# A change to a kernel

A Trainium2 kernel in Tile for eight cores. Each change is traced through the code before it is run; then its result is given, and at the end why.

## The inputs

From the reference program:

~~~python
D_MODEL = 2048
BATCH = 1
SEQ = 256
DEPTH = 2
CHUNK = 64
QBLOCK = 128
N_MIXERS = 2
N_SB_LAYERS = (DEPTH + 1) // 2
N_ML_LAYERS = DEPTH // 2
EPS = 1e-6
SB_HEADS = 16
SB_HEAD_DIM = D_MODEL // SB_HEADS
SB_WIDTH = SB_HEADS * SB_HEAD_DIM
ML_HEADS = 8
ML_QK_DIM = (D_MODEL // 2) // ML_HEADS
ML_V_DIM = D_MODEL // ML_HEADS
ML_QK_WIDTH = ML_HEADS * ML_QK_DIM
ML_V_WIDTH = ML_HEADS * ML_V_DIM
ML_IN_WIDTH = 2 * ML_QK_WIDTH + 2 * ML_V_WIDTH + 2 * ML_HEADS
N_GROUPS = 4
EXPERTS_PER_GROUP = 8
N_EXPERTS = N_GROUPS * EXPERTS_PER_GROUP
TOP_K = 2
EXPERT_FF = D_MODEL // 8
kernel_name = "hybrid_stickbreaking_mlstm_hmoe"
_drawn_inputs = setup_float32
def setup_float32(seed: int = 0) -> dict:
    key = jax.random.key(0)
    ks = jax.random.split(key, 20)
    f32 = jnp.float32
    nrm = lambda k, shape, scale: jax.random.normal(k, shape, f32) * scale
    x = nrm(ks[0], (BATCH, SEQ, D_MODEL), 1.0)
    norm_mix = 1.0 + nrm(ks[1], (DEPTH, D_MODEL), 0.01)
    norm_ffn = 1.0 + nrm(ks[2], (DEPTH, D_MODEL), 0.01)
    norm_final = 1.0 + nrm(ks[3], (D_MODEL,), 0.01)
    sb_w_in = nrm(ks[4], (N_SB_LAYERS, D_MODEL, 3 * SB_WIDTH), D_MODEL ** -0.5)
    sb_w_out = nrm(ks[5], (N_SB_LAYERS, SB_WIDTH, D_MODEL), SB_WIDTH ** -0.5)
    ml_w_in = nrm(ks[6], (N_ML_LAYERS, D_MODEL, ML_IN_WIDTH), D_MODEL ** -0.5)
    ml_b_i = nrm(ks[7], (N_ML_LAYERS, ML_HEADS), 0.1)
    ml_b_f = jnp.linspace(3.0, 6.0, ML_HEADS, dtype=f32)[None, :] + nrm(ks[8], (N_ML_LAYERS, ML_HEADS), 0.1)
    ml_g_head = 1.0 + nrm(ks[9], (N_ML_LAYERS, ML_V_WIDTH), 0.01)
    ml_w_out = nrm(ks[10], (N_ML_LAYERS, ML_V_WIDTH, D_MODEL), ML_V_WIDTH ** -0.5)
    moe_w_group = nrm(ks[11], (DEPTH, D_MODEL, N_GROUPS), D_MODEL ** -0.5)
    moe_b_group = nrm(ks[12], (DEPTH, N_GROUPS), 0.01)
    moe_w_expert = nrm(ks[13], (DEPTH, D_MODEL, N_EXPERTS), D_MODEL ** -0.5)
    moe_b_expert = nrm(ks[14], (DEPTH, N_EXPERTS), 0.01)
    moe_w1 = nrm(ks[15], (DEPTH, N_EXPERTS, D_MODEL, EXPERT_FF), D_MODEL ** -0.5)
    moe_w3 = nrm(ks[16], (DEPTH, N_EXPERTS, D_MODEL, EXPERT_FF), D_MODEL ** -0.5)
    moe_w2 = nrm(ks[17], (DEPTH, N_EXPERTS, EXPERT_FF, D_MODEL), EXPERT_FF ** -0.5)
    return {"x": x, "norm_mix": norm_mix, "norm_ffn": norm_ffn, "norm_final": norm_final,
            "sb_w_in": sb_w_in, "sb_w_out": sb_w_out,
            "ml_w_in": ml_w_in, "ml_b_i": ml_b_i, "ml_b_f": ml_b_f, "ml_g_head": ml_g_head,
            "ml_w_out": ml_w_out,
            "moe_w_group": moe_w_group, "moe_b_group": moe_b_group,
            "moe_w_expert": moe_w_expert, "moe_b_expert": moe_b_expert,
            "moe_w1": moe_w1, "moe_w3": moe_w3, "moe_w2": moe_w2}
def setup_float32(seed=0):
    import zlib
    import numpy as np
    out = dict(_drawn_inputs(seed))
    spreads = {}
    factors = {'norm_final': 34.599,
     'ml_b_i': 64.0,
     'ml_g_head': 13.208,
     'moe_b_group': 2.768,
     'moe_b_expert': 2.706}
    for name, (base, spread) in spreads.items():
        noise = np.random.default_rng([zlib.crc32(name.encode()), seed]).standard_normal(out[name].shape)
        drawn = base * np.exp(spread * noise) if base else spread * noise
        out[name] = __import__('jax').numpy.asarray(drawn.astype(out[name].dtype))
    for name, factor in factors.items():
        out[name] = (out[name] * factor).astype(out[name].dtype)
    return out
def setup_inputs():
    return {k: jnp.asarray(v).astype(jnp.bfloat16) for k, v in setup_float32(0).items()}
~~~

## The kernel

This version passes the check below. Parts that the changes do not touch are left out, as marked.

~~~python
from concourse import mybir
import concourse.bass as bass
from concourse.libnrt import PhysicalAddress, get_dma_mask_from_physical
BF = mybir.dt.bfloat16
F32 = mybir.dt.float32
I32 = mybir.dt.int32
AF = mybir.ActivationFunctionType
ALU = mybir.AluOpType
AX = mybir.AxisListType
GROUPS = [list(range(8))]
EPS = 1e-6
D = 2048
INFLIGHT = 0.875
CAP = 32
def input_shard_spec():
    c = ("core_a", "core_b", "hbm")
    return {
        "sb_w_out": (None, None, c),
        "ml_w_out": (None, None, c),
        "moe_w1": (None, c, None, None),
        "moe_w3": (None, c, None, None),
        "moe_w2": (None, c, None, None),
        "moe_w_group": (None, c, None),
        "moe_w_expert": (None, c, None),
    }
def kernel(tc, ins, outs):
    nc = tc.nc
    with ExitStack() as es:
        es.enter_context(nc.allow_low_precision(reason="bf16 operands"))
        _body(tc, nc, ins, outs, es)
from contextlib import ExitStack
def _body(tc, nc, ins, outs, es):
# ... lines 33 to 35 left out
    tmp = es.enter_context(tc.sbuf_pool(name="tmp", bufs=1))
# ... lines 37 to 39 left out
    vpid = nc.vector.partition_id()
    def big(dt=F32):
        return pp.tile([128, 512 if dt == F32 else 1024], dt, name="big", tag="big")
    def small(dt=F32):
        return ps.tile([128, 512 if dt == F32 else 1024], dt, name="small", tag="small")
    def exchange(*items):
        with tc.collective(replica_groups=GROUPS, shared_outs=[i[0] for i in items], sems=len(items)) as cc:
            ns = [cc.remote_dma_broadcast_einops(o, i, remote_sem=r, sizes={"p": 16} if "h" in pat else None, **{kind: pat}) for (o, i, kind, pat), r in zip(items, cc.sems)]
            for it, r, n in zip(items, cc.sems, ns):
                cc.wait_inc(r, n, acquire=[it[0]])
    NOSYNC = mybir.DependencyInfo(mybir.DependencyClass.NoSync, mybir.DependencyReason.SCHED_ONLY)
    SYNC = mybir.DependencyInfo(mybir.DependencyClass.Sync, mybir.DependencyReason.DATA)
    LNEXP = "natural_log_exp_and_others"
    def lnexp_after(prev):
        p = nc.scalar.preload_act_table_set(LNEXP)
        if prev is not None:
            tc.add_manual_dep(p.ins, prev.ins.name, NOSYNC, reason="table order")
    chain = []
    def wdma(out, in_, mb=0.25, free=False):
# ... lines 59 to 63 left out
        for o, i in halves:
            d = nc.sync.dma_start(out=o, in_=i)
            left = (INFLIGHT if sum(c[1] for c in chain) > 6 else 1.0) - mb
            if not free:
                for p, pmb in reversed(chain):
                    left -= pmb
                    if left < -0.01:
                        tc.add_manual_dep(d.ins, p.ins.name, SYNC, reason="dma pacing")
                        break
            chain.append((d, mb))
    vec0 = consts.tile([32, 128], BF, name="vec0")
    nc.scalar.dma_start(out=vec0[:], in_=ins["norm_mix"].rearrange("l (j p) -> (l j) p", p=128))
    x_in = ins["x"][0]
    xn = act.tile([128, 2, D], BF, name="xn", tag="xn")
# ... lines 78 to 80 left out
    vecs = consts.tile([64, 128], BF, name="vecs")
# ... lines 82 to 84 left out
    xown = act.tile([128, 2, 256], BF, name="xown")
    wq = wp.tile([128, 16, 768], BF, name="wq", tag="wq")
    wqs = ins["sb_w_in"][0].rearrange("(j p) c -> p j c", p=128)
    for s in range(3):
        for h in range(2):
            wdma(wq[:, 8 * h : 8 * h + 8, 256 * s : 256 * s + 256], wqs[:, 8 * h : 8 * h + 8, bass.ds(spid * 256 + 2048 * s, 256)], 0.5, True)
    gfb = consts.tile([128, 256], BF, name="gfb")
    wo = []
    def load_wo(i):
        w = ins["sb_w_out" if i == 0 else "ml_w_out"][0].rearrange("(j p) c -> p j c", p=128)
        wo.append(wp.tile([128, 16, 256], BF, name=f"wo{i}", tag="wo"))
        for h in range(4):
            wdma(wo[i][:, 4 * h : 4 * h + 4, :], w[:, 4 * h : 4 * h + 4, :])
    def load_moe(l):
        w13 = [wp.tile([128, 4, 4, 512], BF, name=f"w13_{q}") for q in range(4)]
        w2 = [wp.tile([128, 8, 512], BF, name=f"w2_{q}") for q in range(4)]
        for q in range(4):
            for u, nm in enumerate(("moe_w1", "moe_w3")):
                for e in range(4):
                    wdma(
                        w13[q][:, e, :, 256 * u : 256 * u + 256],
                        ins[nm][l, e, 512 * q : 512 * q + 512, :].rearrange("(j p) f -> p j f", p=128),
                    )
        for e in range(4):
            for q in range(4):
                wdma(w2[q][:, 2 * e : 2 * e + 2, :], ins["moe_w2"][l, e, :, 512 * q : 512 * q + 512].rearrange("(a p) d -> p a d", p=128))
        return w13, w2
    wifb = consts.tile([128, 2, 16], BF, name="wifb")
    nc.sync.dma_start(out=wifb[:], in_=ins["ml_w_in"][0][bass.ds(spid * 256, 256), 6144:6160].rearrange("(a p) c -> p a c", p=128))
    row = consts.tile([1, 344], BF, name="row")
    nc.sync.dma_start(out=row[:, 88:344], in_=ins["norm_final"][bass.ds(spid * 256, 256)].rearrange("(o c) -> o c", o=1))
    load_wo(0)
    moe_w = load_moe(0)
    wm = wp.tile([128, 16, 768], BF, name="wm", tag="wq")
    wms = ins["ml_w_in"][0].rearrange("(j p) c -> p j c", p=128)
    for h in range(4):
        hs = slice(4 * h, 4 * h + 4)
        wdma(wm[:, hs, 0:256], wms[:, hs, bass.ds(spid * 128 + spid % 2 * 896, 256)])
    for u in range(2):
        for h in range(4):
            hs = slice(4 * h, 4 * h + 4)
            wdma(wm[:, hs, 256 + 256 * u : 512 + 256 * u], wms[:, hs, bass.ds(spid * 256 + 2048 + 2048 * u, 256)])
    lnexp_after(None)
    identf = consts.tile([128, 128], F32, name="identf")
    nc.gpsimd.memset(identf[:], 0.0)
    nc.gpsimd.affine_select(out=identf[:], in_=identf[:], pattern=[[-1, 128]], compare_op=ALU.not_equal, fill=1.0, base=0, channel_multiplier=1)
    ident = consts.tile([128, 128], BF, name="ident")
    nc.vector.tensor_copy(ident[:], identf[:])
    gT = consts.tile([128, 6, 16], F32, name="gT")
    onesb = consts.tile([128, 128], BF, name="onesb")
    nc.vector.memset(onesb[:], 1.0)
    mbias = consts.tile([128, 128], BF, name="mbias")
    nc.gpsimd.memset(mbias[:], 0.0)
    nc.gpsimd.affine_select(out=mbias[:], in_=mbias[:], pattern=[[1, 128]], compare_op=ALU.is_gt, fill=-1e30, base=0, channel_multiplier=-1)
    uincl = consts.tile([128, 128], F32, name="uincl")
    nc.gpsimd.memset(uincl[:], 1.0)
    nc.gpsimd.affine_select(out=uincl[:], in_=uincl[:], pattern=[[1, 128]], compare_op=ALU.is_ge, fill=0.0, base=0, channel_multiplier=-1)
    nrev = consts.tile([128, 128], F32, name="nrev")
    nc.gpsimd.memset(nrev[:], -1.0)
    nc.gpsimd.affine_select(out=nrev[:], in_=nrev[:], pattern=[[-1, 128]], compare_op=ALU.is_ge, fill=0.0, base=0, channel_multiplier=1)
    epsb = consts.tile([128, 1], F32, name="epsb")
    nc.vector.memset(epsb[:], EPS)
    onesf = consts.tile([128, 128], F32, name="onesf")
    nc.vector.memset(onesf[:], 1.0)
    nonesf = consts.tile([128, 128], F32, name="nonesf")
    nc.vector.memset(nonesf[:], -1.0)
    oneb = consts.tile([128, 1], BF, name="oneb")
    nc.vector.memset(oneb[:], 1.0)
    ustr = consts.tile([128, 128], BF, name="ustr")
    nc.gpsimd.memset(ustr[:], 1.0)
    nc.gpsimd.affine_select(out=ustr[:], in_=ustr[:], pattern=[[1, 128]], compare_op=ALU.is_gt, fill=0.0, base=0, channel_multiplier=-1)
    iota1 = consts.tile([128, 32], BF, name="iota1")
    nc.gpsimd.iota(iota1[:], pattern=[[1, 32]], base=1, channel_multiplier=0, allow_small_or_imprecise_dtypes=True)
    rep = consts.tile([32, 4, 8, 16], BF, name="rep")
    nc.gpsimd.memset(rep[:], 0.0)
    nc.gpsimd.affine_select(out=rep[:], in_=rep[:], pattern=[[-1, 4], [-4, 8], [0, 16]], compare_op=ALU.not_equal, fill=1.0, base=0, channel_multiplier=1)
    sl_i = consts.tile([128, 1], I32, name="sl_i")
    nc.gpsimd.iota(sl_i[:], pattern=[[0, 1]], base=0, channel_multiplier=1)
    nc.vector.tensor_single_scalar(sl_i[:], sl_i[:], 15, op=ALU.bitwise_and)
    sidl = consts.tile([128, 2], F32, name="sidl")
    for h in range(2):
        nc.vector.tensor_scalar(sidl[:, h : h + 1], sl_i[:], 1.0 + 16 * h, None, ALU.add)
    cbias = consts.tile([128, 128], BF, name="cbias")
    nc.gpsimd.memset(cbias[:], 0.0)
    nc.gpsimd.affine_select(out=cbias[:], in_=cbias[:], pattern=[[1, 128]], compare_op=ALU.is_ge, fill=1e30, base=0, channel_multiplier=-1)
    wrb = consts.tile([128, 2, 2, 36], BF, name="wrb")
# ... lines 171 to 178 left out
    rbb = consts.tile([128, 2, 36], BF, name="rbb")
    mlb = consts.tile([128, 2, 8], BF, name="mlb")
    def rstd_of(ssq, n, name):
        v = tmp.tile([128, 2], F32, name="rv")
        nc.scalar.activation(v[:], ssq, AF.Ln, scale=1.0 / n, bias=epsb[:])
        r = act.tile([128, 2], F32, name=name)
        nc.scalar.activation(r[:], v[:], AF.Exp, scale=-0.5)
        return r
    E = mybir.EngineType
    es.enter_context(tc.manual_schedule(engines={E.PE, E.DVE, E.Activation}))
    mm = lambda o, l, r, st=False: nc.tensor.matmul(o, lhsT=l, rhs=r, start=st, stop=True, skip_group_check=True)
    def warm(n, after=None):
        pt = small()
        for i in range(n):
            d = nc.tensor.matmul(pt[:].rearrange("p (a b) -> p a b", a=4), lhsT=ident[:], rhs=onesb[:].unsqueeze(1).to_broadcast([128, 4, 128]), start=True, stop=True)
            if after is not None and i == 0:
                tc.add_manual_dep(d.ins, after.ins.name, SYNC, reason="clock")
    def gains(dst, v, n):
        pt = small(BF)
        nc.tensor.transpose(pt[:, 0:n], v[:], ident[0:n, 0:n])
        nc.vector.tensor_copy(dst, pt[:, 0:n].rearrange("p (a b) -> p a b", b=16))
    warm(6)
    gains(gT[:, 0:2, :], vec0, 32)
    ssq0 = act.tile([128, 2, 2], F32, name="ssq0")
    junk = act.tile([128, 1024], BF, name="junk", tag="C")
    hT = act.tile([128, 16, 256], BF, name="hT")
    lo = act.tile([128, 16, 256], BF, name="lo", tag="lo")
    tps = []
    for q in range(4):
# ... lines 208 to 212 left out
        if q % 2 == 0:
            nc.vector.tensor_tensor(hT[:, 4 * q : 4 * q + 4, :], tp[:].rearrange("p (k t) -> p k t", k=4), gT[:, 0, 4 * q : 4 * q + 4].unsqueeze(2).to_broadcast([128, 4, 256]), ALU.mult)
        else:
            for k in range(4):
                nc.scalar.activation(hT[:, 4 * q + k, :], tp[:, 256 * k : 256 * k + 256], AF.Copy, scale=gT[:, 0, 4 * q + k : 4 * q + k + 1])
    for h in range(2):
        for a in range(2):
            nc.scalar.activation(junk[:], xn[:, a, 1024 * h : 1024 * h + 1024], AF.Square, accum_out=ssq0[:, a, h : h + 1])
    for j in range(16):
        nc.vector.scalar_tensor_tensor(lo[:, j, :], tps[j // 4][:, 256 * (j % 4) : 256 * (j % 4) + 256], gT[:, 0, j : j + 1], hT[:, j, :], ALU.mult, ALU.subtract)
    ss0 = act.tile([128, 2], F32, name="ss0")
    nc.vector.tensor_tensor(ss0[:], ssq0[:, :, 0], ssq0[:, :, 1], ALU.add)
    rs0 = rstd_of(ss0[:], D, "rs0")
    rB = act.tile([128, 1, 256], F32, name="rB", tag="pay")
    def proj_t(pt, s, half):
        for h in range(2):
            for j in range(8 * half, 8 * half + 8):
                nc.tensor.matmul(pt[:, 256 * h : 256 * h + 256], lhsT=wq[:, j, 256 * s + 128 * h : 256 * s + 128 * h + 128], rhs=hT[:, j, :], start=(j + h == 0), stop=(j == 15), skip_group_check=True)
    qT = act.tile([128, 2, 256], BF, name="qT")
    kT = act.tile([128, 2, 256], BF, name="kT")
# ... lines 233 to 239 left out
    for a in range(2):
        nc.tensor.matmul(prb[:, 128 * a : 128 * a + 128], lhsT=rs0[:, a : a + 1].to_broadcast([128, 128]), rhs=identf[:], start=True, stop=True)
    nc.scalar.activation(rB[:, 0, :], prb[:, 0:256], AF.Copy)
    rBb = rB[:].to_broadcast([128, 2, 256])
    for pt, dst, c in ((pq, qT, 128.0**-0.5), (pk, kT, 1.0)):
        nc.vector.scalar_tensor_tensor(dst[:], pt[:].rearrange("p (a b) -> p a b", a=2), c, rBb, ALU.mult, ALU.mult)
    vN = act.tile([128, 2, 256], F32, name="vN", tag="n2")
    pv0 = [big(), None]
    def proj_v0(a, u):
        for j in range(16):
            nc.tensor.matmul(pv0[a][:, 0:256], lhsT=(hT, lo)[u][:, j, 128 * a : 128 * a + 128], rhs=wq[:, j, 512:768], start=(u + j == 0), stop=(u + j == 16))
    proj_v0(0, 0)
    gains(gT[:, 2:6, :], vecs, 64)
# ... lines 253 to 262 left out
    for h in range(2):
        az = act.tile([128, 384], F32, name=f"az{h}", tag=("gB", "x2T")[h])
        nc.scalar.activation(az[:], zs[h][:, 0:384], AF.Abs)
        nc.scalar.activation(az[:], az[:], AF.Exp, scale=-1.0)
        nc.scalar.activation(az[:], az[:], AF.Ln, bias=1.0)
        sp = act.tile([128, 384], F32, name=f"sp{h}", tag=("xg", "r1")[h])
        nc.vector.scalar_tensor_tensor(sp[:], zs[h][:, 0:384], 0.0, az[:], ALU.max, ALU.add)
        sps.append(sp)
    nc.scalar.activation(vN[:, 0, :], pv0[0][:, 0:256], AF.Copy, scale=rs0[:, 0:1])
    gown = consts.tile([128, 6, 2], F32, name="gown")
    nc.vector.tensor_copy(gown[:], gT[:, :, bass.ds(vpid * 2, 2)])
    nc.vector.tensor_copy(xown[:], xn[:, :, bass.ds(vpid * 256, 256)])
    def suffix(h):
        z, sp = zs[h], sps[h]
        mm(z[:, 0:256], nrev[:], sp[:, 0:256])
        mm(z[:, 128:256], nonesf[:], sp[:, 256:384])
        mm(z[:, 256:384], nrev[:], sp[:, 256:384])
        A = act.tile([128, 384], F32, name=f"A{h}", tag=("gB", "x2T")[h])
        nc.scalar.activation(A[:], z[:, 0:384], AF.Exp)
        return A
    A = [suffix(0)]
    pv0[1] = big()
# ... lines 285 to 291 left out
    oT = act.tile([128, 2, 256], BF, name="oT")
# ... lines 293 to 301 left out
    mlbo = consts.tile([128, 2, 1], F32, name="mlbo")
    nc.vector.tensor_copy(mlbo[:], mlb[:, :, bass.ds(vpid, 1)])
    wr = consts.tile([128, 2, 2, 36], F32, name="wr")
    wif = consts.tile([128, 2, 16], F32, name="wif")
# ... lines 306 to 308 left out
        nc.gpsimd.tensor_scalar(wif[:, dt, :], wifb[:, dt, :], gown[:, 1, dt : dt + 1], None, ALU.mult)
    def out_proj(l, oT, px):
        gdiag = act.tile([128, 2, 128], F32, name="gdiag")
        for dt in range(2):
            nc.gpsimd.tensor_scalar(gdiag[:, dt, :], identf[:], gown[:, 2 + l, dt : dt + 1], None, ALU.mult)
        oall = act.tile([128, 2, 8, 256], BF, name="oall", tag="lo")
        exchange(*[(oall[:, h, :, 128 * a : 128 * a + 128], oT[:, h, 128 * a : 128 * a + 128], "repeat", "R p t -> S p R t") for h in range(2) for a in range(2)])
        warm(12)
        for h in range(2):
            for a in range(2):
                ts = slice(128 * a, 128 * a + 128)
                for dt in range(2):
                    for r in range(8):
                        mm(px[dt][:, ts], wo[l][:, 2 * r + h, 128 * dt : 128 * dt + 128], oall[:, h, r, ts])
        return gdiag
    def router(l, px, gdiag, xT):
        sq = act.tile([128, 2, 256], BF, name="sq")
        nc.vector.tensor_copy(xT[:, 0, :], px[0][:, 0:256])
        nc.vector.tensor_tensor(sq[:, 0, :], xT[:, 0, :], xT[:, 0, :], ALU.mult)
        nc.vector.tensor_copy(xT[:, 1, :], px[1][:, 0:256])
        nc.scalar.activation(sq[:, 1, :], px[1][:, 0:256], AF.Square)
        pst = small()
        pn = [big(), big()]
        for dt in range(2):
            for a in range(2):
                mm(pst[:, 37 * a : 37 * a + 36], xT[:, dt, 128 * a : 128 * a + 128], wr[:, l, dt, :], a + dt == 0)
        for dt in range(2):
            for a in range(2):
                mm(pst[:, 37 * a + 36 : 37 * a + 37], sq[:, dt, 128 * a : 128 * a + 128], oneb[:])
        payL = act.tile([128, 74], F32, name="payL")
        nc.vector.tensor_copy(payL[:], pst[:, 0:74])
        recL = act.tile([128, 8, 74], F32, name="recL")
        exchange((recL[:], payL[:], "repeat", "R p f -> S p R f"))
        for a in range(2):
            for dt in range(2):
                mm(pn[a][:, 128 * dt : 128 * dt + 128], xT[:, dt, 128 * a : 128 * a + 128], gdiag[:, dt, :], dt == 0)
        warm(5)
        ssm = act.tile([128, 2], F32, name="ssm")
        nc.vector.tensor_reduce(ssm[:], recL[:].rearrange("p r (a c) -> p a c r", a=2)[:, :, 36, :], AX.X, ALU.add)
        st = act.tile([128, 2, 37], F32, name="st")
        got = nc.vector.tensor_reduce(st[:].rearrange("p a b -> p (a b)"), recL[:].rearrange("p r c -> p c r"), AX.X, ALU.add)
        warm(6, got)
        rs = rstd_of(ssm[:], D, "rs_moe")
        pay = act.tile([128, 2, 256], BF, name="pay", tag="pay")
        for a in range(2):
            nc.scalar.activation(pay[:, a, :], pn[a][:, 0:256], AF.Copy, scale=rs[:, a : a + 1])
        lg = act.tile([128, 2, 36], F32, name="lg")
        for a in range(2):
            nc.vector.scalar_tensor_tensor(lg[:, a, :], st[:, a, 0:36], rs[:, a : a + 1], rbb[:, l, :], ALU.mult, ALU.add)
        gm = tmp.tile([128, 2, 1], F32, name="gm")
        nc.vector.tensor_reduce(gm[:], lg[:, :, 0:4], AX.X, ALU.max)
        msk = tmp.tile([128, 2, 4], F32, name="msk")
        nc.vector.tensor_tensor(msk[:], lg[:, :, 0:4], gm[:].to_broadcast([128, 2, 4]), ALU.is_lt)
        el = act.tile([128, 2, 32], F32, name="el")
        for a in range(2):
            nc.vector.scalar_tensor_tensor(
                el[:, a, :].rearrange("p (g e) -> p g e", g=4), msk[:, a, :].unsqueeze(2).to_broadcast([128, 4, 8]), -1e30,
                lg[:, a, 4:36].rearrange("p (g e) -> p g e", g=4), ALU.mult, ALU.add)
        m8 = tmp.tile([128, 2, 8], F32, name="m8")
        for a in range(2):
            nc.vector.max(m8[:, a, :], el[:, a, :])
        sel = act.tile([128, 2, 32], BF, name="sel")
        nc.vector.tensor_tensor(sel[:], el[:], m8[:, :, 1:2].to_broadcast([128, 2, 32]), ALU.is_ge)
        ppos = small()
        nc.tensor.matmul(ppos[:, 0:32], lhsT=ustr[:], rhs=sel[:, 0, :], start=True, stop=True)
        nc.tensor.matmul(ppos[:, 32:64], lhsT=ustr[:], rhs=sel[:, 1, :], start=True, stop=False)
        nc.tensor.matmul(ppos[:, 32:64], lhsT=onesb[:], rhs=sel[:, 0, :], start=False, stop=True)
        warm(1)
        pm1 = act.tile([128, 2, 32], BF, name="pm1")
        nc.vector.scalar_tensor_tensor(pm1[:], ppos[:, 0:64].rearrange("p (a e) -> p a e", a=2), 1.0, sel[:], ALU.add, ALU.mult)
        ptp = small(BF)
        for a in range(2):
            nc.tensor.transpose(ptp[0:32, 128 * a : 128 * a + 128], pm1[:, a, :], ident[:])
        pcnt = small()
        for a in range(2):
            nc.tensor.matmul(pcnt[0:1, 0:32], lhsT=oneb[:], rhs=sel[:, a, :], start=(a == 0), stop=(a == 1))
        pmT = act.tile([32, 256], BF, name="pmT")
        nc.scalar.activation(pmT[:], ptp[0:32, 0:256], AF.Copy)
        S = act.tile([128, 2, 32, 32], BF, name="S", tag="hT")
        for c, a in ((1, 1), (0, 0), (0, 1), (1, 0)):
            eng, op = (nc.gpsimd, ALU.subtract) if c * a else (nc.vector, ALU.is_equal)
            eng.tensor_tensor(S[:, a, 16 * c : 16 * c + 16], iota1[:].unsqueeze(1).to_broadcast([128, 16, 32]), pm1[:, a, 16 * c : 16 * c + 16].unsqueeze(2).to_broadcast([128, 16, 32]), op)
        nc.vector.tensor_scalar(S[:, 1, 16:32], S[:, 1, 16:32], 0.0, None, ALU.is_equal)
        xd = act.tile([128, 2, 8, 128], BF, name="xd", tag="lo")
        xt = act.tile([128, 2, 8, 128], BF, name="xt", tag="xn")
        for c in range(2):
            pts = [big(), big()]
            for a in range(2):
                for dt in range(2):
                    mm(pts[dt][:], pay[:, a, 128 * dt : 128 * dt + 128], S[:, a, 16 * c : 16 * c + 16].rearrange("p e s -> p (e s)"), a == 0)
            nc.scalar.activation(xd[:, 0, 4 * c : 4 * c + 4].rearrange("p r s -> p (r s)"), pts[0][:], AF.Copy)
            nc.vector.tensor_copy(xd[:, 1, 4 * c : 4 * c + 4].rearrange("p r s -> p (r s)"), pts[1][:])
        exchange(*[(xt[:, dt], xd[:, dt], "rearrange", "R p S c -> S p R c") for dt in range(2)])
        cnt = act.tile([1, 1], I32, name="cnt")
        nc.vector.tensor_reduce(cnt[:], pcnt[0:1, 0:32], AX.X, ALU.max)
        _, cv = nc.values_load_multi_w_load_instructions(cnt[:], min_val=0, max_val=256, skip_runtime_bounds_check_because="a count of 0/1 entries over 256 tokens")
        prep = []
        for e2 in range(2):
            pt = small() if e2 == 0 else big()
            for e in range(2):
                nc.tensor.matmul(pt[:, 256 * e : 256 * e + 256], lhsT=rep[:, 2 * e2 + e].rearrange("p r s -> p (r s)"), rhs=pmT[:], start=True, stop=True)
            prep.append(pt)
        warm(7)
        gd = tmp.tile([128, 2, 4], F32, name="gd")
        nc.vector.tensor_tensor(gd[:], lg[:, :, 0:4], gm[:].to_broadcast([128, 2, 4]), ALU.subtract)
        ge = tmp.tile([128, 2, 4], F32, name="ge")
        nc.scalar.activation(ge[:], gd[:], AF.Exp)
        ed = tmp.tile([128, 2, 32], F32, name="ed")
        e2 = tmp.tile([128, 2, 1], F32, name="e2")
        gs = tmp.tile([128, 2, 1], F32, name="gs")
        nc.vector.tensor_tensor(ed[:], el[:], m8[:, :, 0:1].to_broadcast([128, 2, 32]), ALU.subtract)
        nc.vector.tensor_tensor(e2[:], m8[:, :, 1:2], m8[:, :, 0:1], ALU.subtract)
        nc.vector.tensor_reduce(gs[:], ge[:], AX.X, ALU.add)
        nc.scalar.activation(ed[:], ed[:], AF.Exp)
        nc.scalar.activation(e2[:], e2[:], AF.Exp)
        dn = tmp.tile([128, 2, 1], F32, name="dn")
        nc.vector.scalar_tensor_tensor(dn[:], e2[:], 1.0, gs[:], ALU.add, ALU.mult)
        nc.vector.reciprocal(dn[:], dn[:])
        gates = act.tile([128, 2, 32], F32, name="gates")
        nc.vector.tensor_tensor(gates[:], ed[:], dn[:].to_broadcast([128, 2, 32]), ALU.mult)
        Sg = act.tile([128, 2, 4, 32], BF, name="Sg")
        for a in range(2):
            nc.vector.tensor_tensor(Sg[:, a], S[:, a, bass.ds(vpid * 4, 4)], gates[:, a, bass.ds(vpid * 4, 4)].unsqueeze(2).to_broadcast([128, 4, 32]), ALU.mult)
        sc = act.tile([128, 2, 4, 256], BF, name="sc", tag="sc")
        for e2 in range(2):
            for h in range(2):
                nc.vector.tensor_scalar(sc[:, h, 2 * e2 : 2 * e2 + 2, :].rearrange("p a b -> p (a b)"), prep[e2][:], sidl[:, h : h + 1], None, ALU.is_equal)
        return pay, gates, cv, pm1, Sg, sc, xt
    def moe(l, px, gdiag, xT, w13, w2, while_sent):
        pay, gates, cv, pm1, Sg, sc, xt = router(l, px, gdiag, xT)
        with tc.If(cv[0] > CAP):
            overflow(xT, pay, gates, pm1, w13, w2)
        nc.scalar.preload_act_table_set("silu_and_others")
        warm(3)
        hp = big()
        for dt in range(2):
            for r in range(8):
                for e in range(4):
                    nc.tensor.matmul(hp[32 * e : 32 * e + 32, :], lhsT=xt[:, dt, r, 32 * e : 32 * e + 32], rhs=w13[r // 2][:, e, 2 * (r % 2) + dt, :], start=(dt + r == 0), stop=(dt + r == 8), tile_position=(0, 32 * e))
            if dt == 0:
                pg = small()
                for a in range(2):
                    nc.tensor.matmul(pg[:, 2:3], lhsT=Sg[:, a].rearrange("p e s -> p (e s)"), rhs=oneb[:], start=(a == 0), stop=(a == 1))
                gsl = act.tile([128, 1], F32, name="gsl")
                nc.vector.tensor_copy(gsl[:], pg[:, 2:3])
        si = tmp.tile([128, 256], F32, name="si")
        hid = act.tile([128, 256], BF, name="hid")
        hidT = act.tile([128, 2, 128], BF, name="hidT")
        for f in range(2):
# ... lines 458 to 465 left out
        par = act.tile([128, 8, 256], BF, name="par", tag="C")
        parf = par[:].rearrange("p a b -> p (a b)")
        prec = act.tile([128, 6, 256], BF, name="prec")
        precl = act.tile([128, 2, 256], BF, name="precl", tag="xown")
        def evac(i, p, col, pt, w):
            if i % 2:
                nc.scalar.activation(parf[p, col : col + w], pt[p, 0:w], AF.Copy, scale=gsl[p, :])
            else:
                nc.vector.tensor_scalar(parf[p, col : col + w], pt[p, 0:w], gsl[p, :], None, ALU.mult)
        p3, p1 = slice(0, 96), slice(96, 128)
        for dc in range(4):
            pt = big()
            for f in range(2):
                for e in range(3):
                    nc.tensor.matmul(pt[32 * e : 32 * e + 32, :], lhsT=hidT[:, f, 32 * e : 32 * e + 32], rhs=w2[dc][:, 2 * e + f, :], start=(f == 0), stop=(f == 1), tile_position=(0, 32 * e))
            evac(dc, p3, 512 * dc, pt, 512)
        def last(pt, f, col, w):
            nc.tensor.matmul(pt[p1, 0:w], lhsT=hidT[:, f, 96:128], rhs=w2[col // 512][:, 6 + f, col % 512 : col % 512 + w], start=(f == 0), stop=(f == 1), tile_position=(0, 96))
        for i, bank in enumerate((big, small, small)):
            pt = bank()
# ... lines 486 to 492 left out
        for h in range(2):
            evac(1 - h, p1, 1536 + 256 * h, pl[h], 256)
        pat = "R (h p) S c -> S (R p) h c"
        exchange((prec[:], par[p3], "rearrange", pat), (precl[:], par[p1], "rearrange", pat))
        slots = [prec[:, q] if q < 6 else precl[:, q - 6] for q in range(8)], [sc[:, q % 2, q // 2] for q in range(8)]
        while_sent(*slots)
        wake = tmp.tile([1, 1], F32, name="wake")
        lnexp_after(nc.scalar.activation(wake[:], xT[0:1, 0, 0:1], AF.Square))
        return slots
    def overflow(xT, pay, gates, pm1, w13, w2):
        gov = act.tile([128, 2, 4], F32, name="gov")
        nc.vector.tensor_scalar(gov[:], pm1[:, :, bass.ds(vpid * 4, 4)], CAP + 0.5, None, ALU.is_gt)
        nc.vector.tensor_tensor(gov[:], gov[:], gates[:, :, bass.ds(vpid * 4, 4)], ALU.mult)
        rec = wp.tile([128, 8, 512], BF, name="rec", tag="wo")
        exchange((rec[:], pay[:].rearrange("p a c -> p (a c)"), "repeat", "R p f -> S p R f"))
        xf = act.tile([128, 16, 256], BF, name="xf", tag="hT")
        with tc.For_i(0, 8, 1) as j2:
            pt = small()
            for k in range(2):
                for a in range(2):
                    nc.tensor.matmul(pt[:, 256 * k + 128 * a : 256 * k + 128 * a + 128], lhsT=rec[:, bass.ds(j2, 1), 256 * a + 128 * k : 256 * a + 128 * k + 128].rearrange("p o c -> p (o c)"), rhs=ident[:], start=True, stop=True)
            nc.vector.tensor_copy(xf[:, bass.ds(j2 * 2, 2), :].rearrange("p a b -> p (a b)"), pt[:])
        fpar = act.tile([128, 2, 8, 256], BF, name="fpar", tag="lo")
        fh = act.tile([128, 2, 4, 256], BF, name="fh", tag="C")
        with tc.For_i(0, 4, 1) as e:
            for a in range(2):
                pt = small()
                for j in range(16):
                    nc.tensor.matmul(pt[:], lhsT=xf[:, j, 128 * a : 128 * a + 128], rhs=w13[j // 4][:, bass.ds(e, 1), j % 4, :].rearrange("p o c -> p (o c)"), start=(j == 0), stop=(j == 15))
                sf = tmp.tile([128, 256], F32, name="si")
                nc.scalar.activation(sf[:], pt[:, 0:256], AF.Silu)
                hf = tmp.tile([128, 256], F32, name="jn")
                nc.vector.tensor_tensor(hf[:], pt[:, 256:512], sf[:], ALU.mult)
                hb = tmp.tile([128, 256], BF, name="hb")
                nc.vector.tensor_scalar(hb[:], hf[:], gov[:, a, bass.ds(e, 1)], None, ALU.mult)
                pq = small(BF)
                for f in range(2):
                    nc.tensor.transpose(pq[:, 128 * f : 128 * f + 128], hb[:, 128 * f : 128 * f + 128], ident[:])
                nc.vector.tensor_copy(fh[:, a, bass.ds(e, 1), :].rearrange("p o c -> p (o c)"), pq[:, 0:256])
        with tc.For_i(0, 2, 1) as a:
            for dc in range(4):
                pt = small()
                for ef in range(8):
                    nc.tensor.matmul(pt[:], lhsT=fh[:, bass.ds(a, 1), ef // 2, 128 * (ef % 2) : 128 * (ef % 2) + 128].rearrange("p o c -> p (o c)"), rhs=w2[dc][:, ef, :], start=(ef == 0), stop=(ef == 7))
                nc.vector.tensor_copy(fpar[:, bass.ds(a, 1), 2 * dc : 2 * dc + 2, :].rearrange("p o r c -> p (o r c)"), pt[:])
        frec = wp.tile([128, 2, 8, 256], BF, name="frec", tag="wo")
        exchange(*[(frec[:, a], fpar[:, a], "rearrange", "R p S c -> S p R c") for a in range(2)])
        fs = act.tile([128, 512], F32, name="fs", tag="gB")
        for a in range(2):
            nc.vector.tensor_reduce(fs[:, 256 * a : 256 * a + 256], frec[:, a].rearrange("p r c -> p c r"), AX.X, ALU.add)
        for dt in range(2):
            pt = small()
            for a in range(2):
                nc.tensor.transpose(pt[:, 128 * a : 128 * a + 128], fs[:, 256 * a + 128 * dt : 256 * a + 128 * dt + 128], identf[:])
            nc.vector.tensor_tensor(xT[:, dt, :], xT[:, dt, :], pt[:, 0:256], ALU.add)
    px = [big(), big()]
    for dt in range(2):
        for a in range(2):
            mm(px[dt][:, 128 * a : 128 * a + 128], xown[:, a, 128 * dt : 128 * dt + 128], ident[:], a == 0)
    gdiag = out_proj(0, oT, px)
    x1T = act.tile([128, 2, 256], F32, name="x1T", tag="r1")
    pc = []
    def combine0(prec, sc, qs):
        for dt in range(2):
            for q in qs:
                mm(pc[dt][:, 0:256], prec[q][:, 128 * dt : 128 * dt + 128], sc[q], q == 0)
    def sent0(prec, sc):
        warm(4)
        pc.extend([big(), big()])
        combine0(prec, sc, range(6))
        warm(2)
    prec, sc = moe(0, px, gdiag, x1T, *moe_w, sent0)
    load_wo(1)
    moe_w = load_moe(1)
    x2T = act.tile([128, 2, 256], F32, name="x2T", tag="x2T")
    payA = act.tile([128, 256], BF, name="payA")
    payB = act.tile([128, 256], BF, name="payB")
    payG = act.tile([128, 8, 2, 3], F32, name="payG")
    pays = [payA[:], payB[:]]
    sq = act.tile([128, 2, 256], BF, name="sq")
    pts = []
    combine0(prec, sc, range(6, 8))
    for dt in range(2):
        pt = pc[dt]
        nc.vector.tensor_tensor(x2T[:, dt, :], x1T[:, dt, :], pt[:, 0:256], ALU.add)
        nc.scalar.activation(pays[dt], x2T[:, dt, :], AF.Copy, scale=gown[:, 1, dt : dt + 1])
        nc.vector.tensor_tensor(sq[:, dt, :], x2T[:, dt, :], x2T[:, dt, :], ALU.mult)
# ... lines 580 to 586 left out
    for a in range(2):
        nc.vector.tensor_copy(payG[:, :, a, 0:2], pssv[:, a, 0:16].rearrange("p (g h) -> p h g", g=2))
    nc.vector.tensor_copy(payG[:, :, :, 2], pssv[:, :, 16].unsqueeze(1).to_broadcast([128, 8, 2]))
    recA = act.tile([128, 8, 256], BF, name="recA", tag="xn")
    recB = act.tile([128, 8, 256], BF, name="recB", tag="hT")
    recG = act.tile([128, 8, 6], F32, name="recG")
    pair = act.tile([128, 2, 256], BF, name="pair", tag="kT")
# ... lines 594 to 606 left out
    def proj_qk(u, js):
        for j in js:
            mm1(pqk[:, 256 * u : 256 * u + 256], wm[:, j, 128 * u : 128 * u + 128], xg1(j), j, j + u == 0)
    def proj_v(a, js):
        for j in js:
            mm1(pv[:, 256 * a : 256 * a + 256], xg1(j)[:, 128 * a : 128 * a + 128], wm[:, j, 256:512], j, j + a == 0)
    def proj_o(a, js):
        for j in js:
            mm1(po[a][:, 0:256], xg1(j)[:, 128 * a : 128 * a + 128], wm[:, j, 512:768], j, j == 0)
    ev, od = range(0, 16, 2), range(1, 16, 2)
    warm(4)
    proj_qk(0, ev)
    proj_qk(1, ev)
# ... lines 620 to 622 left out
    st1 = act.tile([128, 2, 3], F32, name="st1")
    nc.vector.tensor_reduce(st1[:].rearrange("p a c -> p (a c)"), recG[:].rearrange("p r c -> p c r"), AX.X, ALU.add)
    rs1 = rstd_of(st1[:, :, 2], D, "rs1")
    ifv = act.tile([128, 2, 2], F32, name="ifv")
    for a in range(2):
        nc.vector.scalar_tensor_tensor(ifv[:, a, :], st1[:, a, 0:2], rs1[:, a : a + 1], mlbo[:].rearrange("p g o -> p (g o)"), ALU.mult, ALU.add)
    lf = act.tile([128, 2], F32, name="lf")
    af = tmp.tile([128, 2], F32, name="af")
    nc.scalar.activation(af[:], ifv[:, :, 1], AF.Abs)
    nc.scalar.activation(af[:], af[:], AF.Exp, scale=-1.0)
    nc.scalar.activation(af[:], af[:], AF.Ln, bias=1.0)
    rsk = act.tile([128, 2], F32, name="rsk")
    nc.vector.tensor_scalar(rsk[:], rs1[:], 128.0**-0.5, None, ALU.mult)
    ir1 = act.tile([128, 2], F32, name="ir1")
    nc.vector.reciprocal(ir1[:], rs1[:])
    nc.vector.scalar_tensor_tensor(lf[:], ifv[:, :, 1], 0.0, af[:], ALU.min, ALU.subtract)
    qk = act.tile([128, 2, 256], BF, name="qk", tag="qT")
    mine, other = vpid % 2, (vpid + 1) % 2
    nc.vector.tensor_copy(snd, pqk[:, bass.ds(other * 256, 256)])
    nc.vector.tensor_copy(qk[:, bass.ds(mine, 1), :].rearrange("p o t -> p (o t)"), pqk[:, bass.ds(mine * 256, 256)])
    for arm in tc.SwitchCoreId([E.Pool], n=128):
        peer = PhysicalAddress.from_phys(arm.pa.phys ^ 1)
# ... lines 645 to 653 left out
    bc = act.tile([128, 2], F32, name="bc")
    nc.vector.tensor_copy(bc[:], pb[:, 0:2])
    ac = act.tile([128, 2], F32, name="ac")
    nc.vector.tensor_tensor(ac[:], ifv[:, :, 0], bc[:], ALU.subtract)
    par_ = small()
    for a in range(2):
        nc.tensor.matmul(par_[0:1, 128 * a : 128 * a + 128], lhsT=ac[:, a : a + 1], rhs=identf[:], start=True, stop=True)
    arow = act.tile([1, 256], F32, name="arow")
    nc.vector.tensor_copy(arow[:], par_[0:1, 0:256])
    mrow = act.tile([1, 256], F32, name="mrow")
    nc.vector.tensor_tensor_scan(mrow[:], arow[:], arow[:], 0.0, ALU.max, ALU.max)
    proj_v(1, od[:4])
    proj_v(0, ev[4:])
    proj_v(0, od[4:])
    nc.vector.tensor_copy(qk[:, bass.ds(other, 1), :].rearrange("p o t -> p (o t)"), rq)
    pkq = big()
    mm(pkq[:, 0:256], qk[:, 1, 0:128], qk[:, 0, :], True)
# ... lines 671 to 680 left out
    ex = act.tile([128, 384], F32, name="ex", tag="hid")
    nc.scalar.activation(ex[:, 0:256], pm[:, 0:256], AF.Exp, scale=-1.0, bias=ac[:, 0:1])
    nc.scalar.activation(ex[:, 256:384], pm[:, 256:384], AF.Exp, scale=-1.0, bias=ac[:, 1:2])
    emm = act.tile([128, 2], F32, name="emm")
    nc.vector.tensor_tensor(emm[:], bc[:], pm[:, 384:386], ALU.add)
    nc.scalar.activation(emm[:], emm[:], AF.Exp, scale=-1.0)
    WT = act.tile([128, 384], BF, name="WT")
    nc.vector.scalar_tensor_tensor(WT[:, 0:256], pkq[:, 0:256], rsk[:, 0:1], ex[:, 0:256], ALU.mult, ALU.mult)
    nc.vector.scalar_tensor_tensor(WT[:, 256:384], pkq[:, 256:384], rsk[:, 1:2], ex[:, 256:384], ALU.mult, ALU.mult)
    vx = act.tile([128, 2, 256], BF, name="vx")
# ... lines 691 to 694 left out
    so = act.tile([128, 2, 256], F32, name="so", tag="gB")
    def clamp(a):
        nc.vector.tensor_scalar(so[:, a, :], po[a][:, 0:256], rs1[:, a : a + 1], -80.0, ALU.mult, ALU.max)
    def soexp(a):
        nc.scalar.activation(so[:, a, :], so[:, a, :], AF.Exp, scale=-1.0)
    def soln(a):
        nc.scalar.activation(so[:, a, :], so[:, a, :], AF.Ln, bias=1.0)
# ... lines 702 to 714 left out
    cd = act.tile([128, 2], F32, name="cd")
    nc.scalar.activation(cd[:], pden[:, 0:2], AF.Abs)
    nc.vector.tensor_tensor(cd[:], cd[:], emm[:], ALU.max)
    nc.vector.reciprocal(cd[:], cd[:])
    cd2 = act.tile([128, 2], F32, name="cd2")
    nc.vector.scalar_tensor_tensor(cd2[:], cd[:], 1.0 / 256, cd[:], ALU.mult, ALU.mult)
    soln(0)
    ssn = tmp.tile([128, 2], F32, name="ssn")
    jn = tmp.tile([128, 256], F32, name="jn")
# ... lines 724 to 726 left out
    lcd = act.tile([128, 2], F32, name="lcd")
# ... lines 728 to 730 left out
    for a in range(2):
        nc.scalar.activation(ssn[:, a : a + 1], ssn[:, a : a + 1], AF.Exp, scale=-0.5, bias=lcd[:, a : a + 1])
    clamp(1)
    soexp(1)
    soln(1)
    soexp(1)
    og = act.tile([128, 2, 256], BF, name="og", tag="kT")
    for a in range(2):
        nc.vector.scalar_tensor_tensor(og[:, a, :], pn[a][:, 0:256], ssn[:, a : a + 1], so[:, a, :], ALU.mult, ALU.mult)
    px = [big(), big()]
    for dt in range(2):
        mm(px[dt][:, 0:256], identf[:], x2T[:, dt, :], True)
    tp = [small(BF), small(BF)]
    oT1 = act.tile([128, 2, 256], BF, name="oT")
# ... lines 745 to 748 left out
    nc.scalar.activation(oT1[:, 1, :], tp[1][:, 0:256], AF.Copy, scale=gown[:, 5, 1:2])
    gdiag = out_proj(1, oT1, px)
    x3T = act.tile([128, 2, 256], F32, name="x3T", tag="r1")
    p4 = []
    def combine1(prec, sc, qs):
        for a in range(2):
            for q in qs:
                mm(p4[a][:, 0:256], sc[q][:, 128 * a : 128 * a + 128], prec[q])
    def sent1(prec, sc):
        warm(1)
        p4.extend([big() for a in range(2)])
        for a in range(2):
            for dt in range(2):
                mm(p4[a][:, 128 * dt : 128 * dt + 128], x3T[:, dt, 128 * a : 128 * a + 128], identf[:], dt == 0)
        combine1(prec, sc, range(6))
    prec, sc = moe(1, px, gdiag, x3T, *moe_w, sent1)
    payf = [act.tile([128, 256], BF, name=f"payf{a}") for a in range(2)]
    recf = act.tile([128, 2, 8, 256], BF, name="recf", tag="hT")
    ssf = act.tile([128, 2, 1], F32, name="ssf")
    rsf = act.tile([128, 2, 8, 1], F32, name="rsf")
    jf = [act.tile([128, 256], BF, name=f"jf{a}", tag=("hid", "kT")[a]) for a in range(2)]
    combine1(prec, sc, range(6, 8))
    square = lambda a: nc.scalar.activation(jf[a][:], p4[a][:, 0:256], AF.Square, accum_out=ssf[:, a, :])
    weigh = lambda a: nc.vector.tensor_tensor(payf[a][:], p4[a][:, 0:256], gfb[:], ALU.mult)
# ... lines 773 to 778 left out
    ob = act.tile([128, 2, 8, 256], BF, name="ob", tag="xn")
    v = [tmp.tile([128, 1], F32, name=f"vf{a}") for a in range(2)]
# ... lines 781 to 789 left out
~~~

## The check

Each version is built for the chip and then run in the instruction-level simulator with its race detector on. The run must end, and the outputs must be finite and agree with the reference within bounds. A version can fail by a data race, a semaphore race, a deadlock, NaN or inf, wrong values, a read of memory that it has not written, or a refusal by the build. The simulator fills memory that was never written with NaN and refuses most reads of bytes that still belong to an earlier tile. Tile gives a tile its slot at its first write; tiles of one tag take their slots in the order in which the code first writes them, while other ready work may be reordered; a deadlock over slots is found when the kernel is built.

## Change 1, to the kernel above

~~~diff
--- before.py
+++ after.py
@@ -321,7 +321,26 @@
                     for r in range(8):
                         mm(px[dt][:, ts], wo[l][:, 2 * r + h, 128 * dt : 128 * dt + 128], oall[:, h, r, ts])
         return gdiag
-    def router(l, px, gdiag, xT):
+    def gates_of(lg, gm, el, m8):
+        gd = tmp.tile([128, 2, 4], F32, name="gd")
+        nc.vector.tensor_tensor(gd[:], lg[:, :, 0:4], gm[:].to_broadcast([128, 2, 4]), ALU.subtract)
+        ge = tmp.tile([128, 2, 4], F32, name="ge")
+        nc.scalar.activation(ge[:], gd[:], AF.Exp)
+        ed = tmp.tile([128, 2, 32], F32, name="ed")
+        e2 = tmp.tile([128, 2, 1], F32, name="e2")
+        gs = tmp.tile([128, 2, 1], F32, name="gs")
+        nc.vector.tensor_tensor(ed[:], el[:], m8[:, :, 0:1].to_broadcast([128, 2, 32]), ALU.subtract)
+        nc.vector.tensor_tensor(e2[:], m8[:, :, 1:2], m8[:, :, 0:1], ALU.subtract)
+        nc.vector.tensor_reduce(gs[:], ge[:], AX.X, ALU.add)
+        nc.scalar.activation(ed[:], ed[:], AF.Exp)
+        nc.scalar.activation(e2[:], e2[:], AF.Exp)
+        dn = tmp.tile([128, 2, 1], F32, name="dn")
+        nc.vector.scalar_tensor_tensor(dn[:], e2[:], 1.0, gs[:], ALU.add, ALU.mult)
+        nc.vector.reciprocal(dn[:], dn[:])
+        gates = act.tile([128, 2, 32], F32, name="gates")
+        nc.vector.tensor_tensor(gates[:], ed[:], dn[:].to_broadcast([128, 2, 32]), ALU.mult)
+        return gates
+    def router(l, px, gdiag, xT, w13, w2):
         sq = act.tile([128, 2, 256], BF, name="sq")
         nc.vector.tensor_copy(xT[:, 0, :], px[0][:, 0:256])
         nc.vector.tensor_tensor(sq[:, 0, :], xT[:, 0, :], xT[:, 0, :], ALU.mult)
@@ -384,6 +403,8 @@
             nc.tensor.matmul(pcnt[0:1, 0:32], lhsT=oneb[:], rhs=sel[:, a, :], start=(a == 0), stop=(a == 1))
         pmT = act.tile([32, 256], BF, name="pmT")
         nc.scalar.activation(pmT[:], ptp[0:32, 0:256], AF.Copy)
+        cnt = act.tile([1, 1], I32, name="cnt")
+        nc.vector.tensor_reduce(cnt[:], pcnt[0:1, 0:32], AX.X, ALU.max)
         S = act.tile([128, 2, 32, 32], BF, name="S", tag="hT")
         for c, a in ((1, 1), (0, 0), (0, 1), (1, 0)):
             eng, op = (nc.gpsimd, ALU.subtract) if c * a else (nc.vector, ALU.is_equal)
@@ -399,9 +420,9 @@
             nc.scalar.activation(xd[:, 0, 4 * c : 4 * c + 4].rearrange("p r s -> p (r s)"), pts[0][:], AF.Copy)
             nc.vector.tensor_copy(xd[:, 1, 4 * c : 4 * c + 4].rearrange("p r s -> p (r s)"), pts[1][:])
         exchange(*[(xt[:, dt], xd[:, dt], "rearrange", "R p S c -> S p R c") for dt in range(2)])
-        cnt = act.tile([1, 1], I32, name="cnt")
-        nc.vector.tensor_reduce(cnt[:], pcnt[0:1, 0:32], AX.X, ALU.max)
         _, cv = nc.values_load_multi_w_load_instructions(cnt[:], min_val=0, max_val=256, skip_runtime_bounds_check_because="a count of 0/1 entries over 256 tokens")
+        with tc.If(cv[0] > CAP):
+            overflow(xT, pay, gates_of(lg, gm, el, m8), pm1, w13, w2)
         prep = []
         for e2 in range(2):
             pt = small() if e2 == 0 else big()
@@ -409,37 +430,18 @@
                 nc.tensor.matmul(pt[:, 256 * e : 256 * e + 256], lhsT=rep[:, 2 * e2 + e].rearrange("p r s -> p (r s)"), rhs=pmT[:], start=True, stop=True)
             prep.append(pt)
         warm(7)
-        gd = tmp.tile([128, 2, 4], F32, name="gd")
-        nc.vector.tensor_tensor(gd[:], lg[:, :, 0:4], gm[:].to_broadcast([128, 2, 4]), ALU.subtract)
-        ge = tmp.tile([128, 2, 4], F32, name="ge")
-        nc.scalar.activation(ge[:], gd[:], AF.Exp)
-        ed = tmp.tile([128, 2, 32], F32, name="ed")
-        e2 = tmp.tile([128, 2, 1], F32, name="e2")
-        gs = tmp.tile([128, 2, 1], F32, name="gs")
-        nc.vector.tensor_tensor(ed[:], el[:], m8[:, :, 0:1].to_broadcast([128, 2, 32]), ALU.subtract)
-        nc.vector.tensor_tensor(e2[:], m8[:, :, 1:2], m8[:, :, 0:1], ALU.subtract)
-        nc.vector.tensor_reduce(gs[:], ge[:], AX.X, ALU.add)
-        nc.scalar.activation(ed[:], ed[:], AF.Exp)
-        nc.scalar.activation(e2[:], e2[:], AF.Exp)
-        dn = tmp.tile([128, 2, 1], F32, name="dn")
-        nc.vector.scalar_tensor_tensor(dn[:], e2[:], 1.0, gs[:], ALU.add, ALU.mult)
-        nc.vector.reciprocal(dn[:], dn[:])
-        gates = act.tile([128, 2, 32], F32, name="gates")
-        nc.vector.tensor_tensor(gates[:], ed[:], dn[:].to_broadcast([128, 2, 32]), ALU.mult)
-        Sg = act.tile([128, 2, 4, 32], BF, name="Sg")
-        for a in range(2):
-            nc.vector.tensor_tensor(Sg[:, a], S[:, a, bass.ds(vpid * 4, 4)], gates[:, a, bass.ds(vpid * 4, 4)].unsqueeze(2).to_broadcast([128, 4, 32]), ALU.mult)
         sc = act.tile([128, 2, 4, 256], BF, name="sc", tag="sc")
         for e2 in range(2):
             for h in range(2):
                 nc.vector.tensor_scalar(sc[:, h, 2 * e2 : 2 * e2 + 2, :].rearrange("p a b -> p (a b)"), prep[e2][:], sidl[:, h : h + 1], None, ALU.is_equal)
-        return pay, gates, cv, pm1, Sg, sc, xt
+        gates = gates_of(lg, gm, el, m8)
+        nc.scalar.preload_act_table_set("silu_and_others")
+        Sg = act.tile([128, 2, 4, 32], BF, name="Sg")
+        for a in range(2):
+            nc.vector.tensor_tensor(Sg[:, a], S[:, a, bass.ds(vpid * 4, 4)], gates[:, a, bass.ds(vpid * 4, 4)].unsqueeze(2).to_broadcast([128, 4, 32]), ALU.mult)
+        return Sg, sc, xt
     def moe(l, px, gdiag, xT, w13, w2, while_sent):
-        pay, gates, cv, pm1, Sg, sc, xt = router(l, px, gdiag, xT)
-        with tc.If(cv[0] > CAP):
-            overflow(xT, pay, gates, pm1, w13, w2)
-        nc.scalar.preload_act_table_set("silu_and_others")
-        warm(3)
+        Sg, sc, xt = router(l, px, gdiag, xT, w13, w2)
         hp = big()
         for dt in range(2):
             for r in range(8):
~~~

### Trace

1. The hunks, in order:
- Hunk 1 adds `gates_of(lg, gm, el, m8)`, which holds the gate arithmetic on tmp tiles gd, ge, ed, e2, gs, dn and act tile `gates`. It also adds w13 and w2 to `router`'s parameters.
- Hunk 2 moves the `cnt` reduce of `pcnt` up, before S.
- Hunk 3 leaves the register load after the xd/xt exchange and puts `tc.If(cv[0] > CAP)` with `overflow(...)` right behind it, ahead of `prep`. The tags reached inside are wo, hT, lo, C and gB, plus small PSUM banks.
- Hunk 4 removes the inline gate code and the Sg block. After `sc` come `gates_of`, the silu preload and Sg. The return shrinks to three names, and `moe` loses its If, its preload and `warm(3)`.

2. Does `cnt` read PSUM that is already written? `pcnt[0:1, 0:32]` is filled by two matmuls (start at a=0, stop at a=1) printed above the reduce. The destination is a [1,1] I32 tile in SBUF, and the load reads it later. The early reduce also frees that small bank sooner. This closes.

3. Are all names bound at the new call? `pay`, `lg`, `gm`, `el`, `m8` and `pm1` are written earlier in `router`, and w13 and w2 are now parameters. `xT` is complete by then. `vpid`, used by `overflow`, is global. `moe` passes six arguments to the six parameters, and the returned Sg, sc, xt are all that the printed `moe` lines use. This closes.

4. Does the gate code, traced twice, clash on slots? Inside the If, `gates` is written and last read by the `gov` multiply. After the If, a second `gates` and a second set of tmp tiles are first written. The earlier tiles' readers all stand earlier in the code, so those slots come free. The sources gm, m8, el and lg have later readers, but nothing in between takes their tags.

5. PSUM at the new place: `pts` are evacuated into xd and `ptp` into pmT. `pcnt` was read by `cnt`, and `prep` is not yet allocated. `overflow` takes small banks one after another, each read before the end of its trip. No printed line shows one held across the If.

6. Activation tables: `gates_of` in the If uses Exp, then `overflow` uses Silu; afterwards Exp runs again and silu is preloaded. The Trainium skill says a compiler back end pass normally puts a load before each activation that needs one, so no wrong value follows from the printed lines.

7. Tags of `overflow` against tiles alive at the new place:
- wo: wo0 (or wo1) was last read in `out_proj`; `rec` then `frec` follow in order.
- lo: `xd` was last read by the exchange; `fpar` comes after it.
- C: `par` is written later, after `fh` is dead.
- gB: A0 or `so` is dead.
- hT: `S = act.tile([128, 2, 32, 32], BF, name="S", tag="hT")` is the current holder, and `xf = act.tile([128, 16, 256], BF, name="xf", tag="hT")` asks for the slot.

8. Is S dead when xf is first written? In the old order Sg, the last reader of S, stood before the If. Now `nc.vector.tensor_tensor(Sg[:, a], S[:, a, bass.ds(vpid * 4, 4)], ...)` stands after `prep`, `sc` and `gates_of`, so behind the If. xf's first write, at trip j2 = 0, is `nc.vector.tensor_copy(xf[:, bass.ds(j2 * 2, 2), :]...)`. With one slot in tag hT, that write needs S's release, which depends on both Sg operations. Those are DVE instructions behind the If, and `tc.manual_schedule` lists DVE, so code order holds there. An If block is also scheduled as one unit, so Sg cannot move ahead into it. The cycle is xf write → release of S → Sg → end of If → xf write.

9. Does hT have a second slot? The line that opens `act` is left out. The per-partition sums bear on it: w13 takes 4 × 16 KiB, w2 4 × 8 KiB, wq 24 KiB and wo 8 KiB, so 128 KiB of about 208 with one buffer each. The act tags xn, hT and lo take 8 KiB each, C and sc 4 KiB each, prec 3 KiB, and many others take 1 to 2 KiB. Doubling all of these would pass 80 KiB by estimate. The hand-threaded reuse (az0, A0, so, fs in gB) also fits one slot. One slot is the strong inference.

10. The runtime count does not rescue this: the slot must be assigned whether or not the branch is taken. The remaining places (cnt, PSUM, tables, gates) show nothing that comes earlier. The forecast is a deadlock over tag hT between S and xf, found when the kernel is built; the one unseen premise is the buffer count of `act`.

Verdict before the run: it deadlocks (chance of passing: 6 in 100).

### Result

The version deadlocked.

~~~text
concourse.bass_interp.DeadlockException: Deadlock detected!
Tile xf_878 (needed by I-852, BassTileConditionalBlock from kernel.py::424) is waiting for a slot of tag 'hT' of pool 'act' (bufs=1); all of that tag's slots are held by S_815.
If the tiles on a line above must be live at the same time, raise bufs= for their tag or give some of them another tag.
Core 0, ins I-1036, InstMatmult from kernel.py::430 deadlocked waiting for instruction I-852, BassTileConditionalBlock from kernel.py::424 to start in instruction I-1036
Core 0, ins I-1036, InstMatmult from kernel.py::430 deadlocked waiting for instruction I-1032, InstMatmult from kernel.py::548 to start in instruction I-1036
Core 0, ins I-1037, InstMatmult from kernel.py::430 deadlocked waiting for instruction I-1036, InstMatmult from kernel.py::430 to start in instruction I-1037
Core 0, ins I-1037, InstMatmult from kernel.py::430 deadlocked waiting for instruction I-1032, InstMatmult from kernel.py::548 to start in instruction I-1037
Core 0, ins I-1039, InstMatmult from kernel.py::430 deadlocked waiting for instruction I-1037, InstMatmult from kernel.py::430 to start in instruction I-1039
Core 0, ins I-1042, InstMatmult from kernel.py::193 deadlocked waiting for instruction I-1036, InstMatmult from kernel.py::430 to start in instruction I-1042
Core 0, ins I-1042, InstMatmult from kernel.py::193 deadlocked waiting for instruction I-1040, InstMatmult from kernel.py::430 to start in instruction I-1042
Core 0, ins I-1043, InstMatmult from kernel.py::193 deadlocked waiting for instruction I-1042, InstMatmult from /opt
~~~

## Trying a fix

Step 8 found it. The message adds what step 9 inferred: pool `act` has bufs=1, and `S_815` holds tag `hT` while the conditional block I-852 needs `xf_878`. The matmul lines follow from the block. `S` must have its last reader before the If; `Sg` can carry its slice across.

~~~diff
--- before.py
+++ after.py
@@ -422,4 +422,6 @@
         exchange(*[(xt[:, dt], xd[:, dt], "rearrange", "R p S c -> S p R c") for dt in range(2)])
         _, cv = nc.values_load_multi_w_load_instructions(cnt[:], min_val=0, max_val=256, skip_runtime_bounds_check_because="a count of 0/1 entries over 256 tokens")
+        Sg = act.tile([128, 2, 4, 32], BF, name="Sg")
+        nc.vector.tensor_copy(Sg[:], S[:, :, bass.ds(vpid * 4, 4)])
         with tc.If(cv[0] > CAP):
             overflow(xT, pay, gates_of(lg, gm, el, m8), pm1, w13, w2)
@@ -437,7 +439,6 @@
         gates = gates_of(lg, gm, el, m8)
         nc.scalar.preload_act_table_set("silu_and_others")
-        Sg = act.tile([128, 2, 4, 32], BF, name="Sg")
-        for a in range(2):
-            nc.vector.tensor_tensor(Sg[:, a], S[:, a, bass.ds(vpid * 4, 4)], gates[:, a, bass.ds(vpid * 4, 4)].unsqueeze(2).to_broadcast([128, 4, 32]), ALU.mult)
+        for a in range(2):
+            nc.vector.tensor_tensor(Sg[:, a], Sg[:, a], gates[:, a, bass.ds(vpid * 4, 4)].unsqueeze(2).to_broadcast([128, 4, 32]), ALU.mult)
         return Sg, sc, xt
     def moe(l, px, gdiag, xT, w13, w2, while_sent):
~~~

All readers of `S` now precede the If, so `xf` can take the slot. `Sg` keeps its size and tag, which `overflow` never asks for, so the space total stands. The slice holds zeros and ones, exact in bf16, and the in-place multiply gives the same products. The remaining risk is a second fault hidden by the first, in the gate tiles traced twice or the exchanges around the moved If; nothing printed shows one. Chance of passing: 87 in 100.

The patched version passed the check.

The run confirms that the slot cycle is gone; it was not a run on a chip. The patch cures the fault and keeps the If early, at the price of one more vector copy. The cause's "`S` must have its last reader before the If" is too strong: `xf` could take tag "lo" instead, between the last read of `xd` and the first write of `fpar`. No other printed place needs mending.

## Why change 1 failed

The rule that decides the case, that a tile gets its slot at its first write, is printed with the check. Before the change the same tag was safe because the `Sg` multiply, the last reader of `S`, stood in `router`, while the If came later, in `moe`. Nothing that read `S` was then left behind the block.

On a chip. The build stops while the instructions are being ordered, so no program exists and nothing reaches a chip.

The trace in hindsight. The forecast was right, and step 8 decided it. One small misstatement: step 3 says `vpid` "is global", whereas `vpid = nc.vector.partition_id()` is a local of `_body` that `overflow` closes over; its conclusion stands. Step 1's list of tags is short, since `gov`, the tiles of `gates_of` and the tmp tiles named si, jn and hb are also first written inside the block; none of them is in the cycle. Step 9 inferred one slot from partial sums because the line opening `act` is left out; the message settles it, and 64 + 32 + 24 + 8 = 128 KiB recounts correctly. Whether the doubled gate code of step 4 and the tables of step 6 give right values is settled only in so far as the patched version keeps both and passed.

To carry over. When a conditional block is moved earlier, check for each tile first written inside it whether the tiles that hold its tag's slots still have a use that must stay behind the block. Where every slot is held so (here the only one), that ordering closes a cycle even if the branch is never taken.
